# A change to a kernel

A Trainium2 kernel in raw Bass. Each change is traced through the code before it is run; then its result is given, and at the end why.

## The inputs

From the reference program:

~~~python
D_MODEL = 2048
BATCH = 1
SEQ = 256
DEPTH = 1
DEC_BATCH = 8
DEC_SEQ = 4
PAST_LEN = 2048
PAGE_SIZE = 128
N_MIXERS = 4
D_MIX = D_MODEL
D_GROUP = D_MIX // N_MIXERS
N_SUB = 4
D_SUB = D_GROUP // N_SUB
N_PROJ = 8
CONV_A_W = 31
POOL_WINDOWS = (2, 4, 8, 16)
POOL_BUF = max(POOL_WINDOWS) - 1
SCONV_W = 3
CHUNK = 128
D_FF = int(math.ceil(D_MODEL * 8 / 3 / 256) * 256)
EPS = 1e-6
kernel_name = "hybrid_conv_pool_sconv_sgu_decoder_step"
_drawn_inputs = setup_inputs
def setup_inputs(seed: int = 0) -> dict:
    key = jax.random.key(seed)
    ks = jax.random.split(key, 32)
    f32 = jnp.float32
    nrm = lambda k, shape, s: jax.random.normal(k, shape, f32) * s
    return {
        "x_prompt": nrm(ks[0], (BATCH, SEQ, D_MODEL), 1.0),
        "x_sample": nrm(ks[1], (DEC_BATCH, DEC_SEQ, D_MODEL), 1.0),
        "state_conv_a": nrm(ks[2], (DEPTH, DEC_BATCH, CONV_A_W - 1, D_GROUP), 0.5),
        "state_pool": nrm(ks[3], (DEPTH, DEC_BATCH, POOL_BUF, D_GROUP), 1.0),
        "state_sconv": nrm(ks[4], (DEPTH, DEC_BATCH, SCONV_W - 1, D_GROUP), 0.5),
        "norm_mix_g": 1.0 + nrm(ks[5], (DEPTH, D_MODEL), 0.05),
        "w_in": nrm(ks[6], (DEPTH, D_MODEL, N_PROJ * D_GROUP), D_MODEL ** -0.5),
        "conv_a_w": nrm(ks[7], (DEPTH, CONV_A_W, D_GROUP), CONV_A_W ** -0.5),
        "conv_a_b": nrm(ks[8], (DEPTH, D_GROUP), 0.02),
        "ln_a_g": 1.0 + nrm(ks[9], (DEPTH, D_GROUP), 0.05),
        "ln_a_b": nrm(ks[10], (DEPTH, D_GROUP), 0.02),
        "pool_w": nrm(ks[11], (DEPTH, N_SUB, D_SUB, D_SUB), D_SUB ** -0.5),
        "pool_scale": 1.0 + nrm(ks[12], (DEPTH, D_GROUP), 0.1),
        "sconv_w": nrm(ks[13], (DEPTH, SCONV_W, D_GROUP), SCONV_W ** -0.5),
        "sgu_ln_g": 1.0 + nrm(ks[14], (DEPTH, D_GROUP), 0.05),
        "sgu_ln_b": nrm(ks[15], (DEPTH, D_GROUP), 0.02),
        "sgu_w": nrm(ks[16], (DEPTH, N_SUB, CHUNK, CHUNK), CHUNK ** -0.5),
        "sgu_b": 1.0 + nrm(ks[17], (DEPTH, N_SUB, CHUNK), 0.05),
        "out_norm_g": 1.0 + nrm(ks[18], (DEPTH, D_MIX), 0.05),
        "w_out": nrm(ks[19], (DEPTH, D_MIX, D_MODEL), D_MIX ** -0.5),
        "norm_ffn_g": 1.0 + nrm(ks[20], (DEPTH, D_MODEL), 0.05),
        "w_gate": nrm(ks[21], (DEPTH, D_MODEL, D_FF), D_MODEL ** -0.5),
        "w_up": nrm(ks[22], (DEPTH, D_MODEL, D_FF), D_MODEL ** -0.5),
        "w_down": nrm(ks[23], (DEPTH, D_FF, D_MODEL), D_FF ** -0.5),
        "final_norm_g": 1.0 + nrm(ks[24], (D_MODEL,), 0.05),
    }
def setup_inputs(seed=0):
    import zlib
    import numpy as np
    out = dict(_drawn_inputs(seed))
    spreads = {}
    factors = {'conv_a_b': 3.422, 'ln_a_b': 7.105, 'sgu_ln_b': 2.856, 'sgu_b': 4.098}
    for name, (base, spread) in spreads.items():
        noise = np.random.default_rng([zlib.crc32(name.encode()), seed]).standard_normal(out[name].shape)
        drawn = base * np.exp(spread * noise) if base else spread * noise
        out[name] = __import__('jax').numpy.asarray(drawn.astype(out[name].dtype))
    for name, factor in factors.items():
        out[name] = (out[name] * factor).astype(out[name].dtype)
    return out
~~~

## The kernel

This version passes the check below. Parts that the changes do not touch are left out, as marked.

~~~python
from contextlib import ExitStack
import concourse.bass as bass
from concourse import mybir
from concourse.alu_op_type import AluOpType as ALU
ACT = mybir.ActivationFunctionType
F32 = mybir.dt.float32
F32R = mybir.dt.float32r
P = 128
D = 2048
KD = D // P
SEQ = 256
NB, NS = 8, 4
T = SEQ + NB * NS
# ... lines 14 to 17 left out
CW = 31
PW = 15
SW = 3
EPS = 1e-6
# ... lines 22 to 33 left out
MIX_A, MIX_B, MIX_C, MIX_D = range(4)
OUT_ORDER = [MIX_B, MIX_D, MIX_A, MIX_C]
# ... lines 36 to 55 left out
        ("sgu_ln_g", NG), ("sgu_ln_b", NG), ("out_norm_g", KD), ("norm_ffn_g", KD), ("final_norm_g", KD),
        ("sconv_w", SW * NG), ("conv_a_w", CW * NG)]
VROW, NV = {}, 0
for _name, _rows in VECS:
# ... lines 60 to 66 stand in the diff
TAKEN.update({f"z{n}": ("d_out", n + 1) for n in range(NG)})
MISC = ["s1", "b0", "b1", "b2", "b3", "b_rms", "d_mean", "d_var", "vt0", "vt1", "vt2", "z0", "z1", "z2", "z3",
        "a_mean", "d_rms", "a_var", "a_rms", "c_rms", "s2", "s3"]
MISC_AT = {name: i for i, name in enumerate(MISC)}
# ... lines 71 to 76 left out
PARTS = (slice(0, 144), slice(144, T))
# ... lines 78 to 80 left out
DR, AM = 50, 49
VAR_AT = {6: "s1", 35: "b_rms", 38: "d_var", DR + 1: "d_rms", AM + 4: "a_var", AM + 11: "a_rms", 66: "c_rms",
          T_G0 + 4: "s2"}
IN_PAIR = ("b_rms", "a_var", "a_rms")
# ... lines 85 to 88 left out
def hybrid_step(nc, a, o):
    ctx = ExitStack()
    with ctx:
        def sb(name, cols, dt=F32):
            return ctx.enter_context(nc.sbuf_tensor(name, [P, cols], dt))
        def sem(name):
            return ctx.enter_context(nc.semaphore(name))
        def blocks(t, n=NG):
            return t.rearrange("p (n t) -> p n t", n=n)
        x_sb = sb("x_sb", KD * T)
        xh_sb, xl_sb = sb("xh_sb", KD * T, F32R), sb("xl_sb", KD * T, F32R)
        mh_sb, ml_sb = sb("mh_sb", KD * T, F32R), sb("ml_sb", KD * T, F32R)
        raw = sb("raw", RING * TILE)
        wh, wl = sb("wh", RING * TILE, F32R), sb("wl", RING * TILE, F32R)
# ... lines 103 to 105 left out
        NT = NG * T
        T0, T1, T2, T4 = (blocks(sb(f"work{i}", NT)[:, :]) for i in range(4))
        vt = sb("vt", 3 * GRP)[:, :].rearrange("p (c d) -> p c d", c=3)
        g_sb, p_sb, c_sb = sb("g_sb", NG * GL), sb("p_sb", NG * PL), sb("c_sb", NG * CL)
# ... lines 110 to 112 left out
        sq_sb = sb("sq_sb", NT)
        SQ = blocks(sq_sb[:, :])
        pair = sb("pair", 3 * T)
        B_SUM = blocks(pair[:, 0:2 * T], 2)
        S_A, S_B = pair[:, 0:PL], pair[:, PL:2 * PL]
        norm0 = sb("norm0", 3 * T)
        SETS = [[t[:, i * T:(i + 1) * T] for i in range(3)] for t in (norm0, pair)]
        s_bc = sb("s_bc", T)
        s2_bc = sb("s2_bc", T)
        sum_sq, one_sq = sb("sum_sq", T), sb("one_sq", T)
        prod, prod_s = one_sq[:, 0:SEQ], sum_sq[:, 0:NG * NB * NS]
        ident, ones, ones_d, ones_g = (sb(n, P) for n in ("ident", "ones", "ones_d", "ones_g"))
        vec = sb("vec", NV)
        wt = sb("wt", NG * P)
        bd = sb("bd", NG * NB * NS)
# ... lines 128 to 134 stand in the diff
            return vec[:, VROW[name] + b:VROW[name] + b + 1]
        def tap(k, b):
            return v("conv_a_w", k * NG + b)
# ... lines 138 to 149 left out
        def square_of(b):
            return (T1, T2, T4, SQ)[b // NG][:, b % NG, :]
        def last_square(b):
            return (T0, HU, SG, SQ)[b // NG][:, b % NG, :]
        def gained(b):
            return (T1, T2, T4, T0)[b // NG][:, b % NG, :]
        bank = [ctx.enter_context(nc.psum_tensor(f"bank{i}", [P, 512], F32)) for i in range(BANKS + 2)]
        raw_landed = [sem(f"raw_landed{i}") for i in range(RING)]
        x_landed = [sem(f"x_landed{i}") for i in range(XQ)]
        vec_landed, sgu_landed, mats_landed, hist_landed, corner_landed = (sem(n) for n in (
            "vec_landed", "sgu_landed", "mats_landed", "hist_landed", "corner_landed"))
        first_landed, first_hi, first_lo = (sem(n) for n in ("first_landed", "first_hi", "first_lo"))
        hi_ready, lo_ready, tile_used = sem("hi_ready"), sem("lo_ready"), sem("tile_used")
        banks_full, banks_free = sem("banks_full"), sem("banks_free")
        misc_full, b_out, vt_ready = sem("misc_full"), sem("b_out"), sem("vt_ready")
# ... lines 165 to 171 stand in the diff
        a_cent, a_unit, a_act, a_out = sem("a_cent"), sem("a_unit"), sem("a_act"), sem("a_out")
        squares, x_squares = sem("squares"), sem("x_squares")
        d_rms_ready, a_rms_ready, sums_dve, x_folded = (sem(n) for n in (
            "d_rms_ready", "a_rms_ready", "sums_dve", "x_folded"))
        halved, quartered = sem("halved"), sem("quartered")
        block_sum, short_done = sem("block_sum"), sem("short_done")
        scaled = [sem(f"scaled{m}") for m in range(4)]
        mix_hi, mix_lo = [sem(f"mix_hi{m}") for m in range(4)], [sem(f"mix_lo{m}") for m in range(4)]
        conv_s_prod, conv_s_done, conv_p_prod, conv_p_done = (sem(n) for n in (
            "conv_s_prod", "conv_s_done", "conv_p_prod", "conv_p_done"))
        ffn_silu, ffn_scaled = sem("ffn_silu"), sem("ffn_scaled")
        ffn_sig, h_hi, h_lo = sem("ffn_sig"), sem("h_hi"), sem("h_lo")
# ... lines 184 to 190 stand in the diff
            if t < T_OUT:
                s, kt = divmod(t, PER)
                return w_rows(a["w_in"], kt * TK * P, STRIPS[s] * GRP)
# ... lines 194 to 220 left out
        def misc_bank(name):
            return bank[BANKS + MISC_AT[name] % 2]
        block = ctx.enter_context(nc.Block())
        @block.sync
        def _(sp):
            def load(t, src, lo_count, landed_in):
                if lo_count is not None:
                    sp.wait_ge(lo_ready, lo_count)
                sp.dma_start(slot(raw, t).rearrange("p (k n) -> p k n", k=TK), src).then_inc(raw_landed[landed_in], 16)
            for t in range(T_LOOP):
                if t < XQ:
                    bs = slice(t * TK, (t + 1) * TK)
# ... lines 233 to 250 left out
            for i, h in enumerate(PARTS):
                for m in range(YP[i] // NG, KD // NG):
                    sp.wait_ge(y_ready, i * (KD - YP[0]) // NG + m - YP[i] // NG + 1)
                    bs = slice(m * NG, (m + 1) * NG)
                    sp.dma_start(o["y"][:, bs, h], X[:, bs, h]).then_inc(y_stored, 16)
                for m in range(YP[i] // NG):
                    sp.wait_ge(y_pool, i * YP[0] + m * NG + NG)
                    bs = slice(m * NG, (m + 1) * NG)
                    sp.dma_start(o["y"][:, bs, h], X[:, bs, h]).then_inc(y_stored, 16)
            sp.wait_ge(y_stored, 16 * len(PARTS) * (KD // NG))
# ... lines 261 to 264 left out
        @block.gpsimd
        def _(pool):
            chain = Chain(pool, pool_chain)
# ... lines 268 to 273 stand in the diff
            pool.memset(bd[0:NB * NS, :], 0.0).then_inc(bd_zero, 1)
            pool.memset(G[:, :, 0:CW - 1], 0.0).then_inc(pads_ready, 1)
            pool.memset(PP[:, :, 0:PW], 0.0).then_inc(pads_ready, 1)
# ... lines 277 to 280 left out
            def sum_squares(b, last):
                if b == 0:
                    chain(pool.tensor_tensor(sum_sq[:, :], X[:, b, :], X[:, b, :], ALU.mult))
                    return
                chain(pool.tensor_tensor(one_sq[:, :], X[:, b, :], X[:, b, :], ALU.mult))
                ins = pool.tensor_tensor(sum_sq[:, :], sum_sq[:, :], one_sq[:, :], ALU.add)
                if b == last:
                    ins.then_inc(sums, 1)
                else:
                    chain(ins)
            for b in range(1, KD):
# ... lines 292 to 294 left out
                ins = pool.tensor_tensor(sum_sq[:, :], square_of(0) if b == 1 else sum_sq[:, :], square_of(b), ALU.add)
                if b == KD - 3:
                    ins.then_inc(sums, 1)
                else:
                    chain(ins)
# ... lines 300 to 303 left out
            ys = T1[:, :, SEQ:].rearrange("p b (s r) -> p b s r", s=NB)
            ps = prod_s.rearrange("p (b s r) -> p b s r", b=NG, s=NB)
            pool.wait_ge(misc_full, MISC_AT["s1"] + 1)
# ... lines 307 to 309 left out
            for b in range(NG):
                pool.tensor_scalar(ys[:, b], gs[:, b, :, 0:NS], tap(0, b), v("conv_a_b", b), ALU.mult,
                                   ALU.add).then_inc(conv_s_done, 1)
            for i, b in enumerate(range(NG - 1, VG - 1, -1)):
                acc = T1[:, b, 0:SEQ]
                for k in range(CW - (HANDED if b == VG else 0)):
                    src, at = G[:, b, k:k + SEQ], i * CW + k
                    if k == 0:
                        pool.tensor_scalar(acc, src, tap(0, b), v("conv_a_b", b), ALU.mult, ALU.add).then_inc(conv_p_done, 1)
# ... lines 319 to 327 left out
                    if with_samples:
                        pool.wait_ge(conv_s_prod, k)
                        pool.tensor_tensor(ys, ys, ps, ALU.add).then_inc(conv_s_done, 1)
                    pool.wait_ge(conv_p_prod, at - i)
                    pool.wait_ge(conv_p_done, at)
                    pool.tensor_tensor(acc, acc, prod, ALU.add).then_inc(conv_p_done, 1)
            def block_sums(before, prior):
                pool.wait_ge(squares, before + 2)
                pool.wait_ge(misc_full, MISC_AT[prior] + 1)
                chain(pool.tensor_tensor(one_sq[:, :], SQ[:, 0, :], SQ[:, 1, :], ALU.add))
                for b in range(2, NG):
                    pool.wait_ge(squares, before + b + 1)
                    ins = pool.tensor_tensor(one_sq[:, :], one_sq[:, :], SQ[:, b, :], ALU.add)
                    if b == NG - 1:
                        ins.then_inc(block_sum, 1)
                    else:
                        chain(ins)
            def scale(m, y, r):
                for b in range(NG):
                    g = v("out_norm_g", m * NG + b).to_broadcast([P, T])
                    chain(pool.tensor_tensor(y[:, b, :], y[:, b, :], r, ALU.mult))
                    pool.tensor_tensor(y[:, b, :], y[:, b, :], g, ALU.mult).then_inc(scaled[m], 1)
            pool.wait_ge(conv_p_done, (NG - VG) * CW - HANDED)
# ... lines 351 to 357 stand in the diff
                                   ALU.subtract).then_inc(mix_lo[MIX_D], 1)
            pool.wait_ge(banks_free, use_of(6, NG - 1) + 1)
            for b in range(NG - CG, NG):
                for k in range(SW):
                    for h in range(2):
                        src, acc, w = c_at(b, k)[h], two(T2[:, b, :])[h], v("sconv_w", k * NG + b)
                        if k == 0:
                            ins = pool.tensor_scalar(acc, src, w, None, ALU.mult)
                        else:
                            tmp = two(sum_sq[:, :])[h]
                            wb = w.to_broadcast([P, SEQ]) if h == 0 else w.unsqueeze(2).to_broadcast([P, NB, NS])
                            chain(pool.tensor_tensor(tmp, src, wb, ALU.mult))
                            ins = pool.tensor_tensor(acc, acc, tmp, ALU.add)
                        if h == 1:
                            chain(ins)
                pool.tensor_tensor(T2[:, b, :], T2[:, b, :], s_bc[:, :], ALU.mult).then_inc(short_done, 1)
# ... lines 374 to 380 stand in the diff
                sum_squares(b, KD - 1)
            pool.wait_ge(misc_full, MISC_AT["s2"] + 1)
            for b in range(1, KD - NG):
                pool.wait_ge(last_sq, b + 1)
                ins = pool.tensor_tensor(sum_sq[:, :], last_square(0) if b == 1 else sum_sq[:, :], last_square(b), ALU.add)
                if b == KD - NG - 1:
                    ins.then_inc(sums, 1)
                else:
                    chain(ins)
            pool.wait_ge(y_gained, KD)
            for i, h in enumerate(PARTS):
                pool.wait_ge(s_final, i + 1)
                for b in range(YP[i]):
                    pool.tensor_tensor(X[:, b, h], gained(b)[:, h], s_bc[:, h], ALU.mult).then_inc(y_pool, 1)
        @block.scalar
        def _(act):
            chain = Chain(act, act_chain)
            act.dma_start(vec[:, :], a["vec"]).then_inc(vec_landed, 16)
            def hi(t, landed, used):
                act.wait_ge(raw_landed[t % RING], landed)
                if used is not None:
# ... lines 402 to 406 left out
            def square(src, ready, count, prior=None):
                act.wait_ge(ready, count)
                if prior is not None:
# ... lines 410 to 426 stand in the diff
                act.wait_ge(x_landed[q], 16)
                for b in range(q * TK, (q + 1) * TK):
                    act.activation(XH[:, b, :], X[:, b, :], ACT.Copy, scale=v("norm_mix_g", b)).then_inc(x_hi, 1)
# ... lines 430 to 435 left out
                x_part(q)
                hi_at(q)
            for t in range(T_LOOP):
# ... lines 439 to 445 stand in the diff
                    act.activation(square_of(b), X[:, b, :], ACT.Square).then_inc(x_squares, 1)
# ... lines 447 to 455 stand in the diff
                        act.activation(T0[:, b, :], T0[:, b, :], ACT.Sigmoid).then_inc(gate_sig, 1)
                if t == 12:
                    act.wait_ge(masked, 1)
# ... lines 459 to 469 left out
                if 29 <= t <= 30:
                    for b in (0, 1) if t == 29 else (2, 3):
                        act.wait_ge(misc_full, MISC_AT[f"b{b}"] + 1)
                        act.activation(T2[:, b, :], misc_bank(f"b{b}")[:, 0:T], ACT.Copy,
                                       scale=v("pool_scale", b)).then_inc(b_out, 1)
                if t == 31:
                    square(T2, b_out, NG)
                if t == 43:
                    mixer_hi(MIX_B, T2)
                if t == 35:
                    square(T0, d_cent, NG, "b_rms")
                if t == 40:
                    for b in range(NG):
                        act.wait_ge(d_unit, b + 1)
                        act.activation(T0[:, b, :], T0[:, b, :], ACT.Identity, bias=v("sgu_ln_b", b),
                                       scale=v("sgu_ln_g", b)).then_inc(vn_ready, 1)
                if 42 <= t <= 43:
                    for c in (0, 1) if t == 42 else (2,):
                        n = P if c < 2 else NB * NS
                        act.wait_ge(misc_full, MISC_AT[f"vt{c}"] + 1)
                        act.activation(vt[0:n, c, :], misc_bank(f"vt{c}")[0:n, :], ACT.Copy).then_inc(vt_ready, 1)
                if t == 43:
                    act.dma_start(o["v"], T0[:, :, SEQ:]).then_inc(v_stored, 16)
                if t == 48:
                    square(T4, d_out, NG, "d_var")
                if t == DR + 4:
                    mixer_hi(MIX_D, T4)
# ... lines 497 to 499 left out
                if t == AM + 2:
                    act.wait_ge(block_sum, 1)
                    square(T1, a_cent, NG)
                if t == AM + 6:
                    act.wait_ge(a_stored, 16)
                    for b in range(NG):
                        act.wait_ge(a_unit, b + 1)
                        act.activation(SG[:, b, :], T1[:, b, :], ACT.Sigmoid, bias=v("ln_a_b", b),
                                       scale=v("ln_a_g", b))
                        act.activation(T1[:, b, :], T1[:, b, :], ACT.Identity, bias=v("ln_a_b", b),
                                       scale=v("ln_a_g", b)).then_inc(a_act, 1)
                if t == AM + 8:
                    square(T1, a_out, NG, "a_var")
                if t == 64:
                    square(T2, banks_free, use_of(S_OUT - 1, NG - 1) + 1, "a_rms")
                if t == 65:
                    mixer_hi(MIX_A, T1)
                if t == 67:
                    mixer_hi(MIX_C, T2)
                if T_OUT < t <= T_G0 and t % PER == 0:
                    for b in range((t - T_OUT) // PER * NG - NG, (t - T_OUT) // PER * NG):
                        act.wait_ge(banks_free, use_of(S_OUT + b // NG, b % NG) + 1)
                        act.activation(XH[:, b, :], X[:, b, :], ACT.Copy, scale=v("norm_ffn_g", b)).then_inc(y_hi, 1)
                if t == T_U0:
                    for b in range(NG):
                        act.wait_ge(banks_free, use_of(S_G0, b) + 1)
                        act.activation(T0[:, b, :], SG[:, b, :], ACT.Sigmoid).then_inc(ffn_sig, 1)
# ... lines 527 to 531 left out
            with act.Fori(0, NF - 1) as g:
                for j in range(BODY):
                    t = T_LOOP + j + AHEAD
                    hi(t, g * (16 * BODY // RING) + 16 * (t // RING + 1), g * BODY + (t - RING + 1))
                    if j == PER:
                        for b in range(NG):
                            act.wait_ge(banks_free, g * (S_BODY * NG) + (use_of(S_LOOP, b) + 1))
                            act.activation(T0[:, b, :], SG[:, b, :], ACT.Sigmoid).then_inc(ffn_sig, 1)
                    if j == BODY - 1:
                        hidden_hi(g * (S_BODY * NG) + use_of(S_LOOP + S_BODY - 1, 0))
            def last_squares(m):
                for b in range(m * NG, m * NG + NG):
                    act.wait_ge(banks_free, use_of(S_END, b) + 1)
                    act.activation(last_square(b), X[:, b, :], ACT.Square).then_inc(last_sq, 1)
# ... lines 546 to 561 stand in the diff
        def _(dve):
            chain = Chain(dve, dve_chain)
            taps_done = [0]
            def lo(t, count):
# ... lines 566 to 576 left out
            def in_block(strip, n):
                return strip_block(strip, n, (strip + 1) * PER - 1)
            def x_part(q):
                for b in range(q * TK, (q + 1) * TK):
# ... lines 581 to 609 stand in the diff
            def mixer_lo(m, y):
                for b in range(NG):
                    dve.wait_ge(mix_hi[m], b + 1)
                    dve.tensor_tensor(ML[:, m * NG + b, :], y[:, b, :], MH[:, m * NG + b, :].bitcast(F32),
                                      ALU.subtract).then_inc(mix_lo[m], 1)
            def conv_taps(n):
                for k in range(taps_done[0], taps_done[0] + n):
                    for b in range(VG):
                        src, acc = G[:, b, k:k + SEQ], T1[:, b, 0:SEQ]
                        if k == 0:
                            ins = dve.tensor_scalar(acc, src, tap(0, b), v("conv_a_b", b), ALU.mult, ALU.add)
                        else:
                            dve.wait_ge(conv_done, (k - 1) * VG + b + 1)
                            ins = dve.scalar_tensor_tensor(out=acc, in0=src, scalar=tap(k, b), in1=acc,
                                                           op0=ALU.mult, op1=ALU.add)
                        ins.then_inc(conv_done, 1)
                taps_done[0] += n
            def short_conv(b):
                for k in range(SW):
                    for h in range(2):
                        src, acc, w = c_at(b, k)[h], two(T2[:, b, :])[h], v("sconv_w", k * NG + b)
                        if k == 0:
                            ins = dve.tensor_scalar(acc, src, w, None, ALU.mult)
                        else:
                            ins = dve.scalar_tensor_tensor(out=acc, in0=src, scalar=w, in1=acc,
                                                           op0=ALU.mult, op1=ALU.add)
                        if h == 1:
                            chain(ins)
                chain(dve.tensor_tensor(T2[:, b, :], T2[:, b, :], s_bc[:, :], ALU.mult))
            def pooling(b):
# ... lines 640 to 643 left out
                for level in range(b + 1):
                    dst = (S_A, S_B)[level % 2]
                    start = 2 * width - 1
                    chain(dve.tensor_tensor(dst[:, start:PL], src[:, start:PL], src[:, start - width:PL - width], ALU.add))
                    src, width = dst, 2 * width
                assert width == w
                sums_at = (src[:, PW:PA], src[:, PA:PL].rearrange("p (s r) -> p s r", s=NB)[:, :, PW:PS])
                for h in range(2):
                    ins = dve.scalar_tensor_tensor(out=two(T2[:, b, :])[h], in0=sums_at[h], scalar=1.0 / w,
                                                   in1=p_at(b, PW)[h], op0=ALU.mult, op1=ALU.subtract)
                    chain(ins)
                head = sums_at[0][:, 0:w - 1]
                chain(dve.tensor_tensor(head, head, inv[:, 0:w - 1], ALU.mult))
                dve.tensor_tensor(T2[:, b, 0:w - 1], head, PP[:, b, PW:PW + w - 1], ALU.subtract).then_inc(pooled, 1)
            def residual(b, src):
                dve.tensor_tensor(X[:, b, :], src[:, 0:T], X[:, b, :], ALU.add).then_inc(banks_free, 1)
# ... lines 660 to 664 left out
            def silu(count):
                for n in range(NG):
                    dve.wait_ge(ffn_sig, count + n + 1)
                    dve.tensor_tensor(SG[:, n, :], SG[:, n, :], T0[:, n, :], ALU.mult).then_inc(ffn_silu, 1)
                for n in range(NG):
                    dve.wait_ge(ffn_silu, count + n + 1)
                    dve.tensor_tensor(SG[:, n, :], SG[:, n, :], s_bc[:, :], ALU.mult).then_inc(ffn_scaled, 1)
# ... lines 672 to 678 left out
            for q in range(1, AHEAD):
                x_part(q)
                lo_at(q)
# ... lines 682 to 691 stand in the diff
                        dve.tensor_tensor(T0[:, n, :], src[:, 0:T], s_bc[:, :], ALU.mult).then_inc(banks_free, 1)
                lo_at(t + AHEAD)
                if t in FOLDED:
                    W = (T1, T2, T4)[t]
                    dve.wait_ge(x_squares, t * NG + NG)
                    dve.tensor_tensor(W[:, 0:2, :], W[:, 0:2, :], W[:, 2:4, :], ALU.add).then_inc(x_folded, 1)
# ... lines 698 to 702 left out
                if t == 48:
                    dve.wait_ge(conv_p_done, (NG - VG) * CW - HANDED)
                    for i in range(HANDED):
# ... lines 706 to 708 left out
                        dve.scalar_tensor_tensor(out=T1[:, VG, 0:SEQ], in0=G[:, VG, k:k + SEQ], scalar=tap(k, VG),
                                                 in1=T1[:, VG, 0:SEQ], op0=ALU.mult, op1=ALU.add).then_inc(conv_done, 1)
                    dve.wait_ge(conv_done, CW * VG + HANDED)
                    dve.wait_ge(conv_s_done, NG - 1 + CW)
                    fold(B_SUM, T1, 4)
                if t == 8:
                    chain(dve.tensor_tensor(s2_bc[:, :], s_bc[:, :], s_bc[:, :], ALU.mult))
                if t == 9:
                    for n in range(NG):
                        dve.wait_ge(gate_sig, n + 1)
                        chain(dve.tensor_tensor(T0[:, n, :], T0[:, n, :], s_bc[:, :], ALU.mult))
                if t == 15:
                    dve.wait_ge(hist_landed, 48)
                    for n in range(NG):
                        src, dst, sig = two(in_block(1, n)[:, 0:T]), g_at(n, CW - 1), two(T0[:, n, :])
                        dve.tensor_tensor(dst[0], src[0], sig[0], ALU.mult).then_inc(glu_ready, 1)
                        dve.tensor_tensor(dst[1], src[1], sig[1], ALU.mult).then_inc(banks_free, 1)
                if t == 23:
                    for n in range(NG):
                        src, dst, s = two(in_block(2, n)[:, 0:T]), p_at(n, PW), two(s_bc[:, :])
                        dve.tensor_tensor(dst[0], src[0], s[0], ALU.mult).then_inc(pin_ready, 1)
                        dve.tensor_tensor(dst[1], src[1], s[1], ALU.mult).then_inc(banks_free, 1)
                if t == 24:
# ... lines 732 to 742 stand in the diff
                    for n in range(NG):
                        src = in_block(3, n)
                        dve.tensor_tensor(T0[:, n, :], src[:, 0:T], s_bc[:, :], ALU.mult).then_inc(banks_free, 1)
                if t == 32:
# ... lines 747 to 749 left out
                    fold(B_SUM, T0, 2)
                if t == 34:
                    dve.wait_ge(misc_full, MISC_AT["d_mean"] + 1)
                    for n in range(NG):
# ... lines 754 to 766 stand in the diff
                        dve.wait_ge(misc_full, MISC_AT[f"z{n}"] + 1)
# ... lines 768 to 774 stand in the diff
                    for n in range(NG):
                        src = in_block(5, n)
                        dve.tensor_tensor(T0[:, n, :], src[:, 0:T], s2_bc[:, :], ALU.mult).then_inc(banks_free, 1)
                if t == 55:
                    for n in range(NG):
                        src, dst, ch = two(in_block(6, n)[:, 0:T]), c_at(n, SW - 1), two(T0[:, n, :])
                        dve.tensor_tensor(dst[0], src[0], ch[0], ALU.mult).then_inc(cin_ready, 1)
                        dve.tensor_tensor(dst[1], src[1], ch[1], ALU.mult).then_inc(banks_free, 1)
                if t == AM + 1:
                    dve.wait_ge(misc_full, MISC_AT["a_mean"] + 1)
                    for n in range(NG):
                        dve.tensor_tensor(T1[:, n, :], T1[:, n, :], misc_bank("a_mean")[:, 0:T],
                                          ALU.subtract).then_inc(a_cent, 1)
                if t in (57, 59):
# ... lines 789 to 796 stand in the diff
                    for n in range(NG):
# ... lines 798 to 804 stand in the diff
                        src = in_block(7, n)
                        dve.tensor_tensor(T2[:, n, :], src[:, 0:T], T2[:, n, :], ALU.mult).then_inc(banks_free, 1)
# ... lines 807 to 813 stand in the diff
                    for n in range(NG):
                        s = (t - T_OUT) // PER
                        residual(s * NG + n, strip_block(S_OUT + s, n, t))
                if T_OUT < t <= T_G0 and t % PER == 0:
                    for b in range((t - T_OUT) // PER * NG - NG, (t - T_OUT) // PER * NG):
                        dve.wait_ge(y_hi, b + 1)
                        dve.scalar_tensor_tensor(out=XL[:, b, :], in0=X[:, b, :], scalar=v("norm_ffn_g", b),
# ... lines 821 to 827 stand in the diff
                        dve.tensor_tensor(SG[:, n, :], src[:, 0:T], s_bc[:, :], ALU.mult).then_inc(banks_free, 1)
                if t == T_U0 + 1:
                    silu(0)
# ... lines 831 to 837 left out
            with dve.Fori(0, NF - 1) as g:
# ... lines 839 to 844 left out
                for j in range(BODY):
# ... lines 846 to 848 left out
                    if j == PER - 1:
                        for n in range(NG):
                            src = loop_block(0, n, j)
                            dve.tensor_tensor(SG[:, n, :], src[:, 0:T], s_bc[:, :], ALU.mult).then_inc(banks_free, 1)
# ... lines 853 to 866 left out
            for t in range(T_END, TILES):
                lo_at(t + AHEAD)
                if (t - T_END) % PER_DN == PER_DN - 1:
                    s = (t - T_END) // PER_DN
                    for n in range(NG):
# ... lines 872 to 882 stand in the diff
                    dve.wait_ge(y_gained, (m + 1) * NG)
                    dve.tensor_tensor(X[:, bs, h], (T1, T2, T4, T0)[m][:, :, h], s_all, ALU.mult).then_inc(y_ready, 1)
        @block.tensor
        def _(pe):
            def into(name):
                i = MISC_AT[name]
                if i >= 2:
                    s, count = TAKEN[MISC[i - 2]]
                    pe.wait_ge(SEMS[s], count)
                return misc_bank(name)
            def mean_of(name, ready, src):
                M = into(name)
                pe.wait_ge(*ready)
                pe.matmul(M[:, 0:T], ones_g[:, :], src, start=True, stop=True).then_inc(misc_full, 1)
            def turn(name, parts):
# ... lines 898 to 900 left out
                last.then_inc(misc_full, 1)
            def products(t, banks, moving, first, last, free_count, moving_ready=None):
                W_H, W_L = (slot(x, t).rearrange("p (k n) -> p k n", k=TK) for x in (wh, wl))
                if moving_ready is not None:
                    pe.wait_ge(*moving_ready)
                for n in range(NG):
                    if first and not (isinstance(free_count, int) and free_count + n <= 0):
                        pe.wait_ge(banks_free, free_count + n)
                    for k in range(TK):
                        hi_, lo_ = moving(k)
                        cols = slice(n * P, (n + 1) * P)
                        pe.matmul(banks[n][:, 0:T], W_H[:, k, cols], hi_, start=(first and k == 0), stop=False)
                        pe.matmul(banks[n][:, 0:T], W_H[:, k, cols], lo_, start=False, stop=False)
                        mm = pe.matmul(banks[n][:, 0:T], W_L[:, k, cols], hi_, start=False, stop=(last and k == TK - 1))
# ... lines 915 to 917 left out
            def strip_banks(strip):
                return [bank[use_of(strip, n) % BANKS] for n in range(NG)]
            def tile(t, strip, kt, tiles, xh, xl, base, moving_ready=None):
# ... lines 921 to 927 stand in the diff
                pe.wait_ge(*((first_lo, 1) if k == 0 else (lo_ready, 1)))
                pe.wait_ge(x_lo, k + 1)
                for n in range(NG):
                    w_h, w_l = (x[:, k * GRP + n * P:k * GRP + (n + 1) * P] for x in (wh, wl))
# ... lines 932 to 936 left out
            for t in range(1, T_LOOP):
# ... lines 938 to 944 left out
                         (mix_lo[m], half * TK + TK) if s == 0 else None)
                else:
                    s, kt = divmod(t - T_G0, PER)
# ... lines 948 to 954 stand in the diff
                    pe.matmul(M[:, 0:T], ones_d[:, :], square_of(KD - 2), start=False, stop=False)
                    pe.matmul(M[:, 0:T], ones_d[:, :], square_of(KD - 1), start=False, stop=True).then_inc(misc_full, 1)
                if 28 <= t <= 29:
                    for b in (0, 1) if t == 28 else (2, 3):
                        M = into(f"b{b}")
# ... lines 960 to 962 left out
                        pe.matmul(M[:, 0:T], PWV[:, b, :], T2[:, b, :], start=True, stop=True).then_inc(misc_full, 1)
                if t == 33:
                    mean_of("b_rms", (quartered, 1), SQ[:, 0, :])
                    mean_of("d_mean", (quartered, 2), B_SUM[:, 0, :])
                if t == 37:
                    mean_of("d_var", (quartered, 3), SQ[:, 0, :])
                if 41 <= t <= 42:
                    pe.wait_ge(vn_ready, NG)
                    for c in (0, 1) if t == 41 else (2,):
                        M, n = into(f"vt{c}"), P if c < 2 else NB * NS
                        turn(f"vt{c}", [(M[0:n, b * P:(b + 1) * P], T0[:, b, c * P:c * P + n]) for b in range(NG)])
                if t in (44, 46):
                    pe.wait_ge(vt_ready, 3)
                    pe.wait_ge(masked, 1)
                    pe.wait_ge(corner_landed, 16 * NB)
                    for b in (0, 1) if t == 44 else (2, 3):
                        M, cols = into(f"z{b}"), slice(b * P, (b + 1) * P)
                        for c in range(2):
                            out = M[:, c * P:(c + 1) * P]
                            pe.matmul(out, vt[:, c, cols], WT[:, b, :], start=True, stop=False)
                            pe.matmul(out, ones[0:1, :], BROW[:, b, :], start=False, stop=True)
                        out = M[:, SEQ:T]
                        pe.matmul(out, vt[0:NB * NS, 2, cols], BD[:, b, :], start=True, stop=False)
                        bias = BROW[:, b, 0:NS].unsqueeze(1).to_broadcast([1, NB, NS])
                        pe.matmul(out, ones[0:1, :], bias, start=False, stop=True).then_inc(misc_full, 1)
                if t == AM:
                    mean_of("a_mean", (quartered, 4), B_SUM[:, 0, :])
                if t == DR:
                    mean_of("d_rms", (block_sum, 1), one_sq[:, :])
                if t == AM + 3:
                    mean_of("a_var", (block_sum, 2), one_sq[:, :])
                if t == AM + 10:
                    mean_of("a_rms", (block_sum, 3), one_sq[:, :])
                if t == 65:
                    mean_of("c_rms", (block_sum, 4), one_sq[:, :])
                if t == T_G0 + 3:
                    M = into("s2")
                    pe.wait_ge(sums, 2)
                    pe.matmul(M[:, 0:T], ones_d[:, :], sum_sq[:, :], start=True, stop=True).then_inc(misc_full, 1)
# ... lines 1002 to 1018 left out
            M = into("s3")
# ... lines 1020 to 1026 left out
            pe.matmul(M[:, 0:T], ones_d[:, :], SQ[:, NG - 1, :], start=False, stop=True).then_inc(misc_full, 1)
def kernel(**inputs):
# ... lines 1029 to 1037 left out
    host = {
        "x": tokens.reshape(T, KD, P).transpose(2, 1, 0),
        "vec": np.concatenate([rows(name) for name, _ in VECS], axis=1),
# ... lines 1041 to 1051 left out
    for name, x in host.items():
# ... lines 1053 to 1055 left out
    outs = {n: nc.dram_tensor(f"out_{n}", s, F32, kind="ExternalOutput").ap() for n, s in shapes.items()}
# ... lines 1057 to 1068 left out
~~~

## The check

Each version is built for the chip and then run in the instruction-level simulator with its race detector on. The run must end, and the outputs must be finite and agree with the reference within bounds. A version can fail by a data race, a semaphore race, a deadlock, NaN or inf, wrong values, a read of memory that it has not written, or a refusal by the build. The simulator fills memory that was never written with NaN and refuses most reads of bytes that still belong to an earlier tile. The race detector takes semaphore waits and drains, with what follows from them, as order. Queue order serves between TensorE's matmuls and transposes, except in the row-tile case below; on another engine it does not order a compute instruction's write after an earlier compute instruction's read, whatever the distance. It also counts as data races, when nothing orders them, two engines on one PSUM bank and 32-partition quadrant, reads included; two matmuls from different row tiles of one tiling mode into one bank and quadrant; and two Pool instructions in which different Q7 cores both read or both write the same 16 partitions, the cores being counted from each operand's start partition. A wait on an engine's compute instruction covers its earlier compute instructions. Most reads of SBUF or PSUM bytes last written under another tensor's name are refused, padding included.

## Change 1, to the kernel above

~~~diff
--- before.py
+++ after.py
@@ -60,7 +60,7 @@
     VROW[_name] = NV
     NV += _rows
 NORM = {n: i for i, n in enumerate(["s1", "b_rms", "d_var", "d_rms", "a_var", "a_rms", "c_rms", "s2", "s3"])}
-TAKEN = {n: ("var_ready", i + 1) for n, i in NORM.items()}
+TAKEN = {n: ("var_used", i + 1) for n, i in NORM.items()}
 TAKEN.update({"d_mean": ("d_cent", NG), "a_mean": ("a_cent", NG)})
 TAKEN.update({f"b{n}": ("b_out", n + 1) for n in range(NG)})
 TAKEN.update({f"vt{n}": ("vt_ready", n + 1) for n in range(3)})
@@ -128,7 +128,7 @@
         pw = sb("pw", NG * P)
         brow = sb("brow", NG * P)
         inv = sb("inv", PW)
-        scrap = sb("scrap", 1)
+        scrap, eps = sb("scrap", 1), sb("eps", 1)
         WT, BD = blocks(wt[:, :]), blocks(bd[0:NB * NS, :])
         PWV, BROW = blocks(pw[:, :]), blocks(brow[0:1, :])
         def v(name, b):
@@ -165,7 +165,7 @@
         x_hi, x_lo, y_hi, y_lo = sem("x_hi"), sem("x_lo"), sem("y_hi"), sem("y_lo")
         const_ready, pads_ready, bd_zero, masked = (sem(n) for n in ("const_ready", "pads_ready", "bd_zero", "masked"))
         sums, pool_chain, dve_chain, act_chain = (sem(n) for n in ("sums", "pool_chain", "dve_chain", "act_chain"))
-        var_ready, sd_ready, r_ready = sem("var_ready"), sem("sd_ready"), sem("r_ready")
+        root_ready, var_used = sem("root_ready"), sem("var_used")
         gate_sig, glu_ready, conv_done = sem("gate_sig"), sem("glu_ready"), sem("conv_done")
         pin_ready, cin_ready, pooled = sem("pin_ready"), sem("cin_ready"), sem("pooled")
         d_cent, d_unit, vn_ready, d_out = sem("d_cent"), sem("d_unit"), sem("vn_ready"), sem("d_out")
@@ -184,7 +184,7 @@
         a_stored, b_stored, v_stored, c_stored = (sem(n) for n in ("a_stored", "b_stored", "v_stored", "c_stored"))
         last_sq, y_ready, y_stored = sem("last_sq"), sem("y_ready"), sem("y_stored")
         y_gained, s_final, y_pool = sem("y_gained"), sem("s_final"), sem("y_pool")
-        SEMS = {"b_out": b_out, "vt_ready": vt_ready, "var_ready": var_ready, "d_cent": d_cent, "a_cent": a_cent, "d_out": d_out}
+        SEMS = {"b_out": b_out, "vt_ready": vt_ready, "var_used": var_used, "d_cent": d_cent, "a_cent": a_cent, "d_out": d_out}
         def w_rows(w, row, col):
             return w[row:row + TK * P, col:col + GRP].rearrange("(k p) n -> p k n", k=TK)
         def tile_source(t):
@@ -268,6 +268,7 @@
             chain(pool.memset(ident[:, :], 0.0))
             pool.affine_select(out=ident[:, :], in_=ident[:, :], compare_op=ALU.not_equal, fill=1.0, base=0,
                                pattern=[[-1, P]], channel_multiplier=1).then_inc(const_ready, 1)
+            pool.memset(eps[:, :], EPS).then_inc(const_ready, 1)
             pool.memset(ones[:, :], 1.0).then_inc(const_ready, 1)
             pool.memset(ones_d[:, :], 1.0 / D).then_inc(const_ready, 1)
             pool.memset(ones_g[:, :], 1.0 / GRP).then_inc(const_ready, 1)
@@ -351,7 +352,7 @@
             block_sums(2 * NG, "s1")
             block_sums(3 * NG, "d_rms")
             pool.wait_ge(d_rms_ready, 1)
-            scale(MIX_D, T4, SETS[0][1])
+            scale(MIX_D, T4, SETS[0][0])
             for b in range(NG):
                 pool.wait_ge(mix_hi[MIX_D], b + 1)
                 pool.tensor_tensor(ML[:, MIX_D * NG + b, :], T4[:, b, :], MH[:, MIX_D * NG + b, :].bitcast(F32),
@@ -374,7 +375,7 @@
                 if b == NG - CG:
                     block_sums(4 * NG, "a_var")
             pool.wait_ge(a_rms_ready, 1)
-            scale(MIX_A, T1, SETS[1][1])
+            scale(MIX_A, T1, SETS[1][0])
             block_sums(5 * NG, "a_rms")
             for b in range(KD):
                 pool.wait_ge(banks_free, use_of(S_OUT + b // NG, b % NG) + 1)
@@ -410,17 +411,17 @@
                     act.wait_ge(misc_full, MISC_AT[prior] + 1)
                 for b in range(NG):
                     act.activation(SQ[:, b, :], src[:, b, :], ACT.Square).then_inc(squares, 1)
-            def root(k):
-                act.wait_ge(var_ready, k + 1)
-                s = SETS[k in [NORM[name] for name in IN_PAIR]]
-                act.activation(s[1], s[0], ACT.Sqrt).then_inc(sd_ready, 1)
+            def root(name, cols=slice(0, T)):
+                act.wait_ge(misc_full, MISC_AT[name] + 1)
+                act.activation(SETS[name in IN_PAIR][1][:, cols], misc_bank(name)[:, cols], ACT.Abs_reciprocal_sqrt,
+                               bias=eps[:, :]).then_inc(root_ready, 1)
             def mixer_hi(m, src):
                 for b in range(NG):
                     act.wait_ge(scaled[m], b + 1)
                     act.activation(MH[:, m * NG + b, :], src[:, b, :], ACT.Copy).then_inc(mix_hi[m], 1)
             def table(func):
                 act.activation(scrap[:, :], ones[:, 0:1], func)
-            act.wait_ge(const_ready, 2)
+            act.wait_ge(const_ready, 3)
             table(ACT.Copy)
             act.wait_ge(vec_landed, 16)
             def x_part(q):
@@ -439,7 +440,7 @@
                 if t + AHEAD < XQ:
                     x_part(t + AHEAD)
                 if t == 6:
-                    root(NORM["s1"])
+                    root("s1")
                 if t != 4:
                     hi_at(t + AHEAD)
                 for b in range(min(NG * t, TK * (t + AHEAD)), min(NG * t + NG, TK * (t + AHEAD + 1), KD)):
@@ -447,9 +448,9 @@
                 if t == 4:
                     hi_at(t + AHEAD)
                 if t == 5:
-                    table(ACT.Sqrt)
+                    table(ACT.Abs_reciprocal_sqrt)
                 if t in VAR_AT and t != 6:
-                    root(NORM[VAR_AT[t]])
+                    root(VAR_AT[t])
                 if t == 8:
                     for b in range(NG):
                         act.wait_ge(banks_free, use_of(0, b) + 1)
@@ -546,16 +547,15 @@
             def gain(m):
                 for b in range(m * NG, m * NG + NG):
                     act.activation(gained(b), X[:, b, :], ACT.Copy, scale=v("final_norm_g", b)).then_inc(y_gained, 1)
-            table(ACT.Sqrt)
+            table(ACT.Abs_reciprocal_sqrt)
             for t in range(T_END, TILES):
                 hi_at(t + AHEAD)
                 if t > T_END and (t - T_END) % PER_DN == 0:
                     last_squares((t - T_END) // PER_DN - 1)
                     gain((t - T_END) // PER_DN - 1)
             last_squares(KD // NG - 1)
-            for i, h in enumerate(PARTS):
-                act.wait_ge(var_ready, len(NORM) + i)
-                act.activation(SETS[0][1][:, h], SETS[0][0][:, h], ACT.Sqrt).then_inc(sd_ready, 1)
+            for h in PARTS:
+                root("s3", h)
             act.wait_ge(sums, 3)
             gain(KD // NG - 1)
         @block.vector
@@ -581,29 +581,28 @@
                     dve.wait_ge(x_hi, b + 1)
                     dve.scalar_tensor_tensor(out=XL[:, b, :], in0=X[:, b, :], scalar=v("norm_mix_g", b),
                                              in1=XH[:, b, :].bitcast(F32), op0=ALU.mult, op1=ALU.subtract).then_inc(x_lo, 1)
-            def var_out(name, k_set=0):
-                dve.wait_ge(misc_full, MISC_AT[name] + 1)
-                dve.tensor_scalar(SETS[k_set][0], misc_bank(name)[:, 0:T], EPS, None, ALU.add).then_inc(var_ready, 1)
-            def inv_root(k, dst, k_set=0, cols=slice(0, T), final=None):
-                var, r, t = (x[:, cols] for x in SETS[k_set])
-                dst = dst[:, cols]
-                dve.wait_ge(sd_ready, k + 1)
-                chain(dve.reciprocal(r, r))
-                chain(dve.tensor_tensor(t, r, r, ALU.mult))
-                chain(dve.scalar_tensor_tensor(out=t, in0=t, scalar=-0.5, in1=var, op0=ALU.mult, op1=ALU.mult))
+            def inv_root(name, dst, k_set=0, cols=slice(0, T), final=None, part=0):
+                _, r, t = (x[:, cols] for x in SETS[k_set])
+                dst, k = dst[:, cols], NORM[name] + part
+                dve.wait_ge(root_ready, k + 1)
+                chain(dve.scalar_tensor_tensor(out=t, in0=r, scalar=-0.5, in1=r, op0=ALU.mult, op1=ALU.mult))
+                dve.scalar_tensor_tensor(out=t, in0=misc_bank(name)[:, cols], scalar=EPS, in1=t, op0=ALU.add,
+                                         op1=ALU.mult).then_inc(var_used, 1)
+                dve.wait_ge(var_used, k + 1)
                 ins = dve.scalar_tensor_tensor(out=dst, in0=t, scalar=1.5, in1=r, op0=ALU.add, op1=ALU.mult)
                 if final is not None:
                     ins.then_inc(final, 1)
-                    dve.wait_ge(final, 1 + max(k - NORM["s3"], 0))
+                    dve.wait_ge(final, 1 + part)
                 else:
                     chain(ins)
             def fold(dst, src, i):
                 dve.tensor_tensor(dst[:, 0:2, :], src[:, 0:2, :], src[:, 2:4, :], ALU.add).then_inc(halved, 1)
                 dve.wait_ge(halved, i)
                 dve.tensor_tensor(dst[:, 0, :], dst[:, 0, :], dst[:, 1, :], ALU.add).then_inc(quartered, 1)
-            def scale_mixer(m, y, k, k_set=0):
-                r = SETS[k_set][1]
-                inv_root(k, r, k_set)
+            def scale_mixer(m, y, name, k_set=0):
+                r = SETS[k_set][0]
+                if name is not None:
+                    inv_root(name, r, k_set)
                 for b in range(NG):
                     dve.scalar_tensor_tensor(out=y[:, b, :], in0=y[:, b, :], scalar=v("out_norm_g", m * NG + b),
                                              in1=r, op0=ALU.mult, op1=ALU.mult).then_inc(scaled[m], 1)
@@ -682,10 +681,8 @@
             for t in range(T_LOOP):
                 if t + AHEAD < XQ:
                     x_part(t + AHEAD)
-                if t in VAR_AT:
-                    var_out(VAR_AT[t], VAR_AT[t] in IN_PAIR)
                 if t == 6:
-                    inv_root(NORM["s1"], s_bc[:, :])
+                    inv_root("s1", s_bc[:, :])
                 if t == 7:
                     for n in range(NG):
                         src = in_block(0, n)
@@ -732,11 +729,13 @@
                     dve.wait_ge(banks_free, use_of(2, NG - 1) + 1)
                 if 24 <= t <= 27:
                     pooling(t - 24)
+                if t == 35:
+                    inv_root("b_rms", SETS[1][0], 1)
                 if t == 36:
                     dve.wait_ge(squares, 2 * NG)
                     fold(SQ, SQ, 3)
                 if t == 41:
-                    scale_mixer(MIX_B, T2, NORM["b_rms"], 1)
+                    scale_mixer(MIX_B, T2, None, 1)
                 if t == 48:
                     mixer_lo(MIX_B, T2)
                 if t == 31:
@@ -754,13 +753,13 @@
                         dve.tensor_tensor(T0[:, n, :], T0[:, n, :], misc_bank("d_mean")[:, 0:T],
                                           ALU.subtract).then_inc(d_cent, 1)
                 if t == 38:
-                    inv_root(NORM["d_var"], SETS[0][1])
+                    inv_root("d_var", SETS[0][0])
                 if t == 39:
                     for n in range(NG):
                         src = in_block(4, n)
                         dve.tensor_tensor(T4[:, n, :], src[:, 0:T], s_bc[:, :], ALU.mult).then_inc(banks_free, 1)
                     for n in range(NG):
-                        dve.tensor_tensor(T0[:, n, :], T0[:, n, :], SETS[0][1], ALU.mult).then_inc(d_unit, 1)
+                        dve.tensor_tensor(T0[:, n, :], T0[:, n, :], SETS[0][0], ALU.mult).then_inc(d_unit, 1)
                 if t in (45, 47):
                     for n in (0, 1) if t == 45 else (2, 3):
                         dve.wait_ge(banks_free, use_of(4, n) + 1)
@@ -768,7 +767,7 @@
                         dve.tensor_tensor(T4[:, n, :], misc_bank(f"z{n}")[:, 0:T], T4[:, n, :],
                                           ALU.mult).then_inc(d_out, 1)
                 if t == DR + 1:
-                    inv_root(NORM["d_rms"], SETS[0][1], final=d_rms_ready)
+                    inv_root("d_rms", SETS[0][0], final=d_rms_ready)
                 if t == 47:
                     dve.wait_ge(misc_full, MISC_AT["vt2"] + 1)
                     dve.wait_ge(v_stored, 16)
@@ -789,8 +788,8 @@
                     dve.wait_ge(banks_free, use_of(6, NG - 1) + 1)
                     short_conv((57, 59).index(t))
                 if t == AM + 4:
-                    r = SETS[1][1]
-                    inv_root(NORM["a_var"], r, 1)
+                    r = SETS[1][0]
+                    inv_root("a_var", r, 1)
                     for n in range(NG):
                         dve.tensor_tensor(T1[:, n, :], T1[:, n, :], r, ALU.mult).then_inc(a_unit, 1)
                 if t == AM + 7:
@@ -798,7 +797,7 @@
                         dve.wait_ge(a_act, n + 1)
                         dve.tensor_tensor(T1[:, n, :], T1[:, n, :], SG[:, n, :], ALU.mult).then_inc(a_out, 1)
                 if t == AM + 11:
-                    inv_root(NORM["a_rms"], SETS[1][1], 1, final=a_rms_ready)
+                    inv_root("a_rms", SETS[1][0], 1, final=a_rms_ready)
                 if t == 63:
                     dve.wait_ge(short_done, CG)
                     for n in range(NG):
@@ -807,7 +806,7 @@
                 if t == 66:
                     mixer_lo(MIX_A, T1)
                 if t == 66:
-                    scale_mixer(MIX_C, T2, NORM["c_rms"])
+                    scale_mixer(MIX_C, T2, "c_rms")
                 if t == 67:
                     mixer_lo(MIX_C, T2)
                 if T_OUT <= t < T_G0 and t % PER == PER - 1:
@@ -821,7 +820,7 @@
                                                  in1=XH[:, b, :].bitcast(F32), op0=ALU.mult,
                                                  op1=ALU.subtract).then_inc(y_lo, 1)
                 if t == T_G0 + 4:
-                    inv_root(NORM["s2"], s_bc[:, :])
+                    inv_root("s2", s_bc[:, :])
                 if t == T_U0 - 1:
                     for n in range(NG):
                         src = strip_block(S_G0, n, t)
@@ -872,11 +871,8 @@
                         residual(s * NG + n, strip_block(S_END + s, n, t))
             dve.wait_ge(last_sq, KD - NG + 2)
             dve.tensor_tensor(one_sq[:, :], SQ[:, 0, :], SQ[:, 1, :], ALU.add).then_inc(sums_dve, 1)
-            dve.wait_ge(misc_full, MISC_AT["s3"] + 1)
-            for h in PARTS:
-                dve.tensor_scalar(SETS[0][0][:, h], misc_bank("s3")[:, h], EPS, None, ALU.add).then_inc(var_ready, 1)
             for i, h in enumerate(PARTS):
-                inv_root(NORM["s3"] + i, s_bc[:, :], cols=h, final=s_final)
+                inv_root("s3", s_bc[:, :], cols=h, final=s_final, part=i)
                 s_all = s_bc[:, h].unsqueeze(1).to_broadcast([P, NG, h.stop - h.start])
                 for m in range(YP[i] // NG, KD // NG):
                     bs = slice(m * NG, (m + 1) * NG)
@@ -921,7 +917,7 @@
                 pe.wait_ge(lo_ready, t + 1)
                 products(t, strip_banks(strip), lambda k: (xh[:, base + k, :], xl[:, base + k, :]), kt == 0,
                          kt == tiles - 1, use_of(strip, 0) - BANKS + 1, moving_ready)
-            pe.wait_ge(const_ready, 4)
+            pe.wait_ge(const_ready, 5)
             for _ in range(WARM):
                 pe.matmul(bank[BANKS + 1][:, 0:P], ones[:, :], ones_d[:, :], start=True, stop=True)
             for k in range(TK):
@@ -948,7 +944,7 @@
                     tile(t, S_G0 + s, kt, PER, XH, XL, kt * TK, (y_lo, kt * TK + TK) if s == 0 else None)
                 if t == 5:
                     M = into("s1")
-                    pe.wait_ge(const_ready, 4)
+                    pe.wait_ge(const_ready, 5)
                     pe.wait_ge(sums, 1)
                     pe.matmul(M[:, 0:T], ones_d[:, :], sum_sq[:, :], start=True, stop=False)
                     pe.wait_ge(x_squares, KD)
~~~

### Trace

1. The hunks, in order.
 - `TAKEN`: the release of the norm entries moves from `var_ready` to `var_used`, same counts i+1.
 - A new SBUF tensor `eps` [128,1] is added beside `scrap`.
 - Semaphores `var_ready`, `sd_ready`, `r_ready` become `root_ready`, `var_used`; `SEMS` follows.
 - Pool writes `eps`, one more `const_ready` increment.
 - Pool's two `scale` calls read `SETS[..][0]`, not `[1]`.
 - Act's `root` reads the misc PSUM bank, with bias `eps`, and writes `SETS[..][1]`; the start wait goes from 2 to 3.
 - Calls to `root` and `table` take the new name and function.
 - The end loop calls `root("s3", h)` for both column halves.
 - DVE: `var_out` goes; `inv_root` reads the bank itself; `scale_mixer` may skip it.
 - The b_rms inverse root moves from t = 41 to t = 35; results land in `SETS[..][0]`.
 - The s3 tail loses its wait and `var_ready` loop, and passes `part=i`.
 - PE's `const_ready` waits go from 4 to 5.

2. Is `eps` written before it is read? Pool's increments come as `ident` 1, `eps` 2, `ones` 3, `ones_d` 4, `ones_g` 5. Act waits for 3, which covers `eps` and the `ones` column that `table` reads. PE waits for 5, covering all five. Any other `const_ready` wait on a left-out line cannot be judged.

3. Is the arithmetic right? r ≈ 1/√(var+eps) from `activation(..., bias=eps)`. Then t = (r·−0.5)·r, then t = (bank+EPS)·t, then dst = (t+1.5)·r. That is one Newton step, r(1.5 − 0.5·v·r²). The Trainium skill warns of accuracy trouble with `Rsqrt` and does not mention `Abs_reciprocal_sqrt`; the Newton step squares down a small relative error. The bank-reading operation has one PSUM tensor input, `t` being in SBUF, so the VectorE limit of one PSUM input is kept.

4. Are the counts right? `root_ready` rises once each for s1, b_rms, d_var, d_rms, a_var, a_rms, c_rms, s2: eight. The two s3 halves give 9 and 10. `inv_root` waits for `k + 1`: s1 waits 1, b_rms 2, s2 8, s3 part 0 waits 9, part 1 waits 10. `var_used` rises in the same order on DVE, and each chained wait is `k + 1`.

5. Are the bank releases sound? `into("b1")` (index 2) waits for s1's `var_used` ≥ 1. `into("d_var")` (index 7) waits for `MISC[5]`, b_rms, so `var_used` ≥ 2. That increment now comes at DVE t = 35, ahead of DVE's t = 38 wait on d_var; left at t = 41, DVE would have blocked at 38 for ever. `into("s3")` (21) waits for c_rms, `var_used` ≥ 7. The DVE read waits on `root_ready`, so a release also covers Act's earlier full-width read. No cycle appears here.

6. The moved b_rms result. `SETS[1][0]` is `pair[:, 0:T]`, also `B_SUM[:, 0, :]`, which PE reads for d_mean. DVE at t = 34 waits `misc_full` for d_mean before the t = 35 write, so the PE read is done. Between 35 and 41 no printed line overwrites `pair`; `fold(B_SUM, T1, 4)` is at t = 48, after `scale_mixer` at 41.

7. Act's b_rms write goes to `SETS[1][1]`, `pair[:, T:2T]`, which is `B_SUM[:, 1, :]`. DVE's `fold(B_SUM, T0, 2)` at t = 32 writes and then reads it. Which wait holds Act back? Formerly `var_ready` came from DVE at t = 35. Now Act waits for `misc_full` ≥ 6, the b_rms matmul, which needs only `quartered` 1; the second fold gives `quartered` 2, and d_mean makes `misc_full` 7. The root's own wait does not order the fold. `hi_at(35 + AHEAD)` comes before it on Act and waits on PE's tile use, which might reach past d_mean; `RING`, `AHEAD` and that line are left out. This stays open.

8. The other roots over shared scratch. a_var's root writes `pair[:, T:2T]` after `misc_full` 18; a_mean is 16 and waited for `quartered` 4, so that fold is finished. d_rms writes `norm0` after `block_sum` 1, whose squares follow `d_out`, on DVE behind the d_var root. c_rms overwrites `SETS[0][0]`, read by Pool's `scale(MIX_D, ...)`; its matmul waits for `block_sum` 4, a later Pool instruction, which covers that read.

9. The mid-kernel bank readers. Act reads bank 7's set (odd index 5, b_rms) while DVE may read d_mean in the other misc bank: different banks. For each full-width norm, DVE's bank read waits for that very root. Those pairs are ordered.

10. The tail. s3 has index 21, hence misc bank `BANKS + 1`. Act runs
 `for h in PARTS: root("s3", h)`.
 The first reads `misc_bank("s3")[:, 0:144]` and brings `root_ready` to 9; the second reads `[:, 144:288]` of the same bank and brings it to 10. Both wait only for `misc_full` ≥ 22, and no wait on DVE stands between.
 DVE with part 0 has k = 8, waits `root_ready` ≥ 9, does the SBUF product, and then runs `in0=misc_bank(name)[:, cols]` on columns 0:144.

11. Does anything order that DVE read against Act's second read? Value 9 covers Act's first root only. The second root does not wait for `var_used` 9. DVE's wait for 10 comes in part 1, after the part-0 read. So VectorE and ScalarE may read one bank on all four quadrants with no order between them. Disjoint columns do not help: the Trainium skill's PSUM page says ScalarE and VectorE reads of one bank and quadrant collide even at disjoint columns. The check counts reads too.

12. Did the old form have this? There DVE copied both halves from PSUM to `SETS[0][0]`, and Act read SBUF; only one engine read the bank. The change made the second reader. After part 0, DVE's part-1 read waits for `root_ready` 10 and is ordered.

13. Weighing. Step 10's pair is unordered on every schedule, whatever the left-out constants are; step 7's possible one is of the same kind and would come earlier. Values look right and no deadlock was found. The forecast is a data race: a PSUM bank conflict between Act's second s3 root and DVE's first s3 bank read, unless the step 7 pair is reported before it.

Verdict before the run: it fails with a data race (chance of passing: 7 in 100).

### Result

The version failed with a data race.

~~~text
PsumBankConflict: PSUM bank conflict (core 0): DVE READ(bank7) and the earlier Activation READ(bank7) both use PSUM bank 7, partitions 0-31, and nothing orders them: the earlier instruction is Activation instruction #614 and engine DVE is only synchronized with Activation instructions through #613.
Prior Instruction I-2020 : ACT Activation wait:S[misc_full]>=22 out=[dt.float32@norm0_set+432:[[864, 128], [1, 144]]] in=[dt.float32@bank7_set+144:[[512, 128], [1, 144]], dt.float32@eps_set:[[1, 128], [1, 1]], 1, 0] func=ActivationFunctionType.Abs_reciprocal_sqrt  update:S[root_ready]++1
Current Instruction I-3120 : DVE TensorScalarPtr wait:S[dve_chain]>=50 out=[dt.float32@norm0_set+576:[[864, 128], [1, 144]]] in=[dt.float32@bank7_set:[[512, 128], [1, 144]], 0.000001, dt.float32@norm0_set+576:[[864, 128], [1, 144]]] op0=AluOpType.add reverse0=False op1=AluOpType.mult reverse1=False apply_transpose=False is_tensor_scalar_addr=False is_scalar_tensor_tensor=True is_tensor_tensor_scan=False negate_second_output=False  update:S[var_used]++1
~~~

## Trying a fix

Steps 10 and 11 found this: Activation #614, I-2020, is the second `root("s3", h)` on `bank7`, and I-3120 is the part-0 bank read, ordered only through #613 by `root_ready` 9. DVE must wait for 10 before either part; the other norms have one full-width root each.

~~~diff
--- before.py
+++ after.py
@@ -872,4 +872,5 @@
             dve.wait_ge(last_sq, KD - NG + 2)
             dve.tensor_tensor(one_sq[:, :], SQ[:, 0, :], SQ[:, 1, :], ALU.add).then_inc(sums_dve, 1)
+            dve.wait_ge(root_ready, NORM["s3"] + len(PARTS))
             for i, h in enumerate(PARTS):
                 inv_root("s3", s_bc[:, :], cols=h, final=s_final, part=i)
~~~

`NORM["s3"] + len(PARTS)` is 8 + 2 = 10, the increment of the second s3 root, so both Act reads of the bank precede any DVE read of it. Act's second root needs only `misc_full` 22 and no later DVE step, so no cycle arises. The count is reached exactly. What remains is the accuracy of the new function, judged only after the run ends; the Newton step makes a large error unlikely. Chance of passing: 90 in 100.

The patched version passed the check.

The run confirms the cause: with one more wait the race is gone, though the patched version was not run on a chip. The patch cures the fault. It gives up the overlap of Act's second s3 root with DVE's part 0; every hunk of the change stays. "DVE must wait for 10" is too strong: Act's second root could wait for `var_used` ≥ 9 instead, which orders the pair the other way.

## Why change 1 failed

The rule is the check's: two engines on one PSUM bank and quadrant need an order, reads included. The Trainium skill's PSUM page states the same hazard. Before the change DVE alone read the s3 result from the bank.

A run on a chip can go wrong (not tried here): the page measured ScalarE-read with VectorE-read raising `PSUM_COLLISION`, even at disjoint columns, with mostly wrong data for colliding readers when the accesses overlap in time.

The trace in hindsight. Steps 10 and 11 decided it: they name the reported pair and the value that fails to order it, and the recount from the code agrees.

Step 7 stays open on the page because `RING`, `AHEAD` and `hi_at` are left out. The patched version keeps the b_rms root's wait, `misc_full` ≥ 6, and its write to `pair[:, T:2T]`, and it passed, so the check found no race there; on a chip this is not run. The same pass settles the accuracy and deadlock doubts of steps 3 to 5 for this check, and found no fault from the `const_ready` waits that step 2 could not judge.

To carry over. When two engines access one PSUM bank and 32-partition quadrant, check that each access by one is ordered, in either direction, against every access by the other, not only against the part whose result it consumes; disjoint columns and read-only access give no protection.
